# A change to a kernel

A Trainium2 kernel in raw Bass. Each change is traced through the code before it is run; then its result is given, and at the end why.

## The inputs

From the reference program:

~~~python
D_MODEL = 1024
BATCH = 1
SEQ = 256
DEPTH = 2
N_MIXERS = 2
N_CONV_LAYERS = (DEPTH + 1) // 2
N_ATTN_LAYERS = DEPTH // 2
D_FF = 2816
CONV_WIDTH = 31
DIFF_HEAD_DIM = 64
N_DIFF_HEADS = D_MODEL // (2 * DIFF_HEAD_DIM)
Q_BLOCK = 128
EPS = 1e-6
kernel_name = "hybrid_conformer_conv_diff_attn_macaron"
_drawn_inputs = setup_inputs
def setup_inputs(seed: int = 0) -> dict:
    key = jax.random.key(seed)
    ks = jax.random.split(key, 24)
    D, F, W, H, d = D_MODEL, D_FF, CONV_WIDTH, N_DIFF_HEADS, DIFF_HEAD_DIM
    NC, NA = N_CONV_LAYERS, N_ATTN_LAYERS
    nrm = lambda k, shape, s: jax.random.normal(k, shape, jnp.float32) * s
    gain = lambda k, shape: 1.0 + nrm(k, shape, 0.02)
    return {
        "x": nrm(ks[0], (BATCH, SEQ, D), 1.0),
        "ffn_norm": gain(ks[1], (DEPTH, 2, D)),
        "ffn_w_in": nrm(ks[2], (DEPTH, 2, D, 2 * F), D ** -0.5),
        "ffn_w_out": nrm(ks[3], (DEPTH, 2, F, D), F ** -0.5),
        "mix_norm": gain(ks[4], (DEPTH, D)),
        "conv_w_in": nrm(ks[5], (NC, D, 2 * D), D ** -0.5),
        "conv_b_in": nrm(ks[6], (NC, 2 * D), 0.02),
        "conv_dw": nrm(ks[7], (NC, W, D), W ** -0.5),
        "conv_dw_b": nrm(ks[8], (NC, D), 0.02),
        "conv_ln_g": gain(ks[9], (NC, D)),
        "conv_ln_b": nrm(ks[10], (NC, D), 0.02),
        "conv_w_out": nrm(ks[11], (NC, D, D), D ** -0.5),
        "conv_b_out": nrm(ks[12], (NC, D), 0.02),
        "attn_w_qkv": nrm(ks[13], (NA, D, 3 * D), D ** -0.5),
        "attn_q_norm": gain(ks[14], (NA, d)),
        "attn_k_norm": gain(ks[15], (NA, d)),
        "attn_lq1": nrm(ks[16], (NA, d), 0.1),
        "attn_lk1": nrm(ks[17], (NA, d), 0.1),
        "attn_lq2": nrm(ks[18], (NA, d), 0.1),
        "attn_lk2": nrm(ks[19], (NA, d), 0.1),
        "attn_subln_g": gain(ks[20], (NA, 2 * d)),
        "attn_w_out": nrm(ks[21], (NA, D, D), D ** -0.5),
    }
def setup_inputs(seed=0):
    import zlib
    import numpy as np
    out = dict(_drawn_inputs(seed))
    spreads = {}
    factors = {'ffn_norm': 3.373,
     'mix_norm': 2.917,
     'conv_b_in': 3.73,
     'conv_ln_g': 3.484,
     'conv_ln_b': 3.742,
     'attn_q_norm': 7.459,
     'attn_k_norm': 7.827,
     'attn_subln_g': 6.488}
    for name, (base, spread) in spreads.items():
        noise = np.random.default_rng([zlib.crc32(name.encode()), seed]).standard_normal(out[name].shape)
        drawn = base * np.exp(spread * noise) if base else spread * noise
        out[name] = __import__('jax').numpy.asarray(drawn.astype(out[name].dtype))
    for name, factor in factors.items():
        out[name] = (out[name] * factor).astype(out[name].dtype)
    return out
~~~

## The kernel

This version passes the check below. Parts that the changes do not touch are left out, as marked.

~~~python
import math
from contextlib import ExitStack
import numpy as np
import concourse.bass as bass
from concourse import mybir
ALU = mybir.AluOpType
ACT = mybir.ActivationFunctionType
F32 = mybir.dt.float32
F32R = mybir.dt.float32r
AX_X = mybir.AxisListType.X
P = 128
D = 1024
T = 256
TT = T // P
KT = D // P
F = 2816
W = 31
PAD = W - 1
H = 8
DH = 64
EPS = 1e-6
DEPTH = 2
LAMBDA_INIT = 0.8 - 0.6 * math.exp(-0.3 * 1)
HUGE = 3e38
FAR = 1e36
CH = 256
FCH = F // CH
BANK = 512
UNIT = 2048
HALF = UNIT // 2
RAW = 3
RING = 6
AHEAD = 4
MIX = 7552
VK = 3
ROWS = W + 3
PC = 64
GROUPS = (D - VK * P) // PC
SHIFTS = 16
LAG = SHIFTS - 1
HALVES = 2 * GROUPS
HALF_COLS = SHIFTS * PC
DIAG_RING = 4
STAGES = [("ffn", 0, 0, FCH), ("conv", 0, 0, 2 * D // BANK), ("ffn", 0, 1, FCH),
          ("ffn", 1, 0, FCH), ("attn", 1, 0, 3 * D // BANK), ("ffn", 1, 1, FCH)]
SECOND = {"ffn": FCH, "conv": KT // 2, "attn": KT // 2}
UNIT0, CHUNK0, OUT0, FFN0 = [], [], [], []
_u = _c = _o = _f = 0
for _kind, _, _, _chunks in STAGES:
# ... lines 50 to 57 left out
UNITS = _u
CONV, ATTN = 1, 4
POWERS = [("turn", 0, 0), ("turn", 1, 0), ("ln", 0, 0), ("turn", 2, 0), ("turn", 3, 0), ("turn", 4, 0)] \
    + [("qk", m, t) for m in range(4) for t in range(TT)] \
    + [("out", g, t) for g in range(2) for t in range(TT)] + [("turn", 5, 0)]
POWER_AT = {key: n for n, key in enumerate(POWERS)}
GROUP = 4
QKV_CHUNKS = [0, 2, 4, 1, 3, 5]
Q_OR_K = [0, 1, 3, 4]
STEPS = H * TT
EARLY = 4
TAPS_DONE = [VK * W - EARLY - 2, VK * W - EARLY - 1, VK * W]
def trunk(nc, x, ffn_norm, mix_norm, conv_b_in, conv_b_out,
          attn_q_norm, attn_k_norm, attn_lq1, attn_lk1, attn_lq2, attn_lk2, attn_subln_g,
          shape_consts, conv_table, conv_diags, units, out):
    with ExitStack() as ctx:
        def sb(name, shape, dt=F32):
            return ctx.enter_context(nc.sbuf_tensor(name, shape, dt))
        def sem(name):
            return ctx.enter_context(nc.semaphore(name))
        raw = [sb(f"raw{i}", [P, UNIT]) for i in range(RAW)]
        w_hi = [sb(f"w_hi{i}", [P, UNIT], F32R) for i in range(RING)]
        w_lo = [sb(f"w_lo{i}", [P, UNIT], F32R) for i in range(RING)]
        xs = sb("xs", [P, TT, D])
        xg = sb("xg", [P, TT, D])
        gain = sb("gain", [P, 2, D])
        a_hi = sb("a_hi", [P, KT, T], F32R)
        a_lo = sb("a_lo", [P, KT, T], F32R)
        h_hi = sb("h_hi", [P, 2, 2, T], F32R)
        h_lo = sb("h_lo", [P, 2, 2, T], F32R)
        hs = sb("hs", [P, 2, TT, CH])
        hid, sil = hs[:, 0, :, :], hs[:, 1, :, :]
        consts = sb("consts", [P, P + 2 * P])
        ident = consts[:, 0:P]
        dist = consts[:, P:3 * P]
        ss = sb("ss", [P, 6, TT, 2])
        rstd = sb("rstd", [P, 6, TT])
        msq = sb("msq", [P, 6, TT])
# ... lines 96 to 99 left out
        acc = ctx.enter_context(nc.psum_tensor("acc", [P, 4, BANK], F32))
        pg = ctx.enter_context(nc.psum_tensor("pg", [P, 2, BANK], F32))
        pt = ctx.enter_context(nc.psum_tensor("pt", [P, 2, BANK], F32))
# ... lines 103 to 110 left out
        cv = mix[:, at:at + KT * T].rearrange("p (k n) -> p k n", k=KT)
# ... lines 112 to 127 left out
        at += 1
        assert at <= MIX
        b_in = xg
        at = 0
        qT = mix[:, at:at + H * T].rearrange("p (h n) -> p h n", h=H)
        at += H * T
        kT = mix[:, at:at + H * T].rearrange("p (h n) -> p h n", h=H)
# ... lines 135 to 159 left out
        raw_ready = [sem(f"raw_ready{i}") for i in range(RAW)]
        hi_done = sem("hi_done")
        lo_done = sem("lo_done")
        unit_begun = sem("unit_begun")
        x_loaded = [sem(f"x_loaded{t}") for t in range(TT)]
        consts_loaded = sem("consts_loaded")
        gain0_loaded = sem("gain0_loaded")
        gain_loaded = [sem("gain_loaded0"), sem("gain_loaded1")]
        x_ready = sem("x_ready")
        xg_ready = sem("xg_ready")
        turned = sem("turned")
        a_hi_done = sem("a_hi_done")
        a_lo_done = sem("a_lo_done")
# ... lines 173 to 178 left out
        chunk_out = sem("chunk_out")
        hid_turned = sem("hid_turned")
        h_hi_done = sem("h_hi_done")
# ... lines 182 to 225 left out
        block = ctx.enter_context(nc.Block())
        def sums(g):
            return acc[:, 2 + g % 2, 0:P]
        def by_parity(j):
            return (pg, pt)[j // 2][:, j % 2, :].rearrange("p (i n) -> p i n", i=2)
        @block.sync
        def _(sp):
            def load(n):
                if n >= RAW:
                    sp.wait_ge(lo_done, 2 * (n - RAW + 1))
                sp.dma_start(raw[n % RAW][:, :], units[n]).then_inc(raw_ready[n % RAW], 16)
            for t in range(TT):
                sp.dma_start(xs[:, t, :], x[0, t * P:(t + 1) * P, :]).then_inc(x_loaded[t], 16)
            for n in range(UNITS):
                load(n)
            for half in range(2):
                for t in range(TT):
                    sp.wait_ge(x_ready, 4 * 5 + 2 * half + t + 1)
                    sp.dma_start(out[0, t * P:(t + 1) * P, half * BANK:(half + 1) * BANK],
                                 xs[:, t, half * BANK:(half + 1) * BANK]).then_inc(out_stored, 16)
            sp.wait_ge(out_stored, 16 * 4)
        @block.gpsimd
        def _(pool):
            gains = [ffn_norm[0, 0], mix_norm[0], ffn_norm[0, 1], ffn_norm[1, 0], mix_norm[1], ffn_norm[1, 1]]
            def load_gain(n):
                pool.dma_start(gain[:, n % 2, :], gains[n].partition_broadcast(P)).then_inc(gain_loaded[n % 2], 16)
# ... lines 252 to 259 left out
            for n, (kind, a, t) in enumerate(POWERS):
# ... lines 261 to 268 left out
                pool.wait_ge(mean_done, n + 1)
                nc.gpsimd.tensor_tensor(dst, src, exponent[:, 0:src.shape[-1]], ALU.pow).then_inc(power_done, 1)
                if kind == "turn" and a == 0:
                    pool.wait_ge(hi_done, 2 * 8)
                    load_gain(1)
                    pool.dma_start(table, conv_table).then_inc(table_loaded, 16)
                    pool.dma_start(b_out, conv_b_out[0].partition_broadcast(P)).then_inc(b_out_loaded, 16)
                if kind == "turn" and a < 4:
                    pool.wait_ge(xg_ready, 4 * (a + 1))
                    load_gain(a + 2)
                if kind == "turn" and a == 0:
                    for h in range(DIAG_RING):
# ... lines 281 to 295 left out
        def _(pe):
            def unit_ready(n, i=0):
                pe.wait_ge(lo_done, 2 * (n + 1) + i * 2 * RING)
# ... lines 299 to 307 left out
                    if ends is not None:
                        mm.then_inc(ends, 1)
            def first_unit(n, part, banks, hooks={}, i=0, norm=None):
                if n:
                    unit_ready(n, i)
                else:
                    pe.wait_ge(lo_done, 1)
                hi, lo = w_hi[n % RING], w_lo[n % RING]
                pieces = [(k, t) for k in range(4) for t in range(TT)]
                if norm is not None:
                    pieces.sort(key=lambda piece: piece[1])
                for j, (k, t) in enumerate(pieces):
                    if j in hooks:
                        hooks[j]()
                    if norm is not None and k == 0:
                        pe.wait_ge(a_lo_done, 4 * norm + 2 * part + t + 1)
                    if n == 0 and j == 2:
                        unit_ready(n)
                    kt = 4 * part + k
                    cols = slice(k * BANK, (k + 1) * BANK)
                    tok = slice(t * P, (t + 1) * P)
                    end = kt == KT - 1
                    products([banks[t]], a_hi[:, kt, tok], a_lo[:, kt, tok], [(hi[:, cols], lo[:, cols])],
                             kt == 0, end, j == 0, chunk_done if end else None)
            def second_unit(s, n, left, first, last, hooks={}, i=0, by_tile=False):
                unit_ready(n, i)
                hi, lo = w_hi[n % RING], w_lo[n % RING]
                def part(k, t, halves, end, begins):
                    s_hi, s_lo = left(k)
                    tok = slice(t * P, (t + 1) * P)
                    moves = [(hi[:, k * D + h * BANK:k * D + (h + 1) * BANK],
                              lo[:, k * D + h * BANK:k * D + (h + 1) * BANK]) for h in halves]
                    products([acc[:, 2 * t + h, :] for h in halves], s_hi[:, tok], s_lo[:, tok], moves,
                             first and k == 0, end, begins, acc_done if end else None)
                if last:
                    for h in range(2):
                        for t in range(TT):
                            if h == t == 1 and s + 1 < len(STAGES):
                                turn(s + 1, 0, 0)
                            for k in range(2):
                                part(k, t, (h,), k == 1, h == t == k == 0)
                else:
                    pieces = [(k, t) for k in range(2) for t in range(TT)]
                    if by_tile:
                        pieces.sort(key=lambda piece: piece[1])
                    for j, (k, t) in enumerate(pieces):
                        if j in hooks:
                            hooks[j]()
                        part(k, t, (0, 1), False, j == 0)
            def turn(r, half, t):
                pe.wait_ge(xg_ready, 4 * r + 2 * half + t + 1)
                if half:
                    pe.wait_ge(a_lo_done, 4 * r + t + 1)
                for k in range(4):
                    mm = pe.transpose(pt[:, t, k * P:(k + 1) * P],
                                      xg[:, t, half * BANK + k * P:half * BANK + (k + 1) * P], ident)
                mm.then_inc(turned, 1)
            def enter(s, banks):
                turn(s, 0, 1)
                first_unit(UNIT0[s], 0, banks, {5: lambda: turn(s, 1, 0), 6: lambda: turn(s, 1, 1)}, norm=s)
                first_unit(UNIT0[s] + 1, 1, banks, norm=s)
            def ffn(s):
                f, u, o0 = FFN0[s], UNIT0[s], OUT0[s]
                banks = [pg[:, t, :] for t in range(TT)]
                banks0 = [acc[:, 2 * t, :] for t in range(TT)]
                def turn_hidden(c, i=0):
                    pe.wait_ge(chunk_out, 2 * (o0 + c + 1) + i * 4)
                    for k in range(2):
                        for t in range(TT):
                            mm = pe.transpose(pt[:, 0, (2 * k + t) * P:(2 * k + t + 1) * P],
                                              hid[:, t, k * P:(k + 1) * P], ident)
                    mm.then_inc(hid_turned, 1)
                def hidden_ready(c, i=0):
                    pe.wait_ge(h_lo_done, FCH * f + c + 1 + i * 2)
                def left(slot):
                    return lambda k: (h_hi[:, slot, k, :], h_lo[:, slot, k, :])
                enter(s, banks0)
                def chunk(c, b, i, first):
                    if c > 1:
                        pe.wait_ge(chunk_out, 2 * (o0 + c) + i * 4)
                    n = u + 2 + 3 * (c - 1)
                    first_unit(n, 0, banks, {4: lambda: turn_hidden(c - 1, 0)} if first else {}, i)
                    first_unit(n + 1, 1, banks, {}, i)
                    hidden_ready(c - 1, i)
                    second_unit(s, n + 2, left((c - 1) % 2), first, False, {2: lambda: turn_hidden(c, i)}, i)
                chunk(1, 1, 0, True)
                chunk(2, 0, 0, False)
                with pe.Fori(0, (FCH - 3) // 2) as i:
                    chunk(3, 1, i, False)
                    chunk(4, 0, i, False)
                hidden_ready(FCH - 1)
                second_unit(s, u + 32, left((FCH - 1) % 2), False, True)
            def a_left(w):
                return lambda k: (a_hi[:, 2 * w + k, :], a_lo[:, 2 * w + k, :])
# ... lines 402 to 478 left out
            def attn(s):
# ... lines 480 to 580 left out
                second_unit(s, u + 14, a_left(2), False, False,
                            {1: lambda: turn_o(1, 1), 2: lambda: pe.wait_ge(o_lo_done, 4)}, by_tile=True)
                second_unit(s, u + 15, a_left(3), False, True)
            pe.wait_ge(consts_loaded, 16)
            turn(0, 0, 0)
            for s, (kind, _, _, _) in enumerate(STAGES):
                {"ffn": ffn, "conv": conv, "attn": attn}[kind](s)
        @block.scalar
        def _(act):
            def round_half(n, half, i=0):
                if half == 0:
                    act.wait_ge(raw_ready[n % RAW], 16 * (n // RAW + 1) + i * (16 * RING // RAW))
                    if n >= RING:
                        act.wait_ge(unit_begun, n - RING + 2 + i * RING)
                cols = slice(half * HALF, (half + 1) * HALF)
                nc.scalar.copy(w_hi[n % RING][:, cols], raw[n % RAW][:, cols]).then_inc(hi_done, 1)
            def tick(n, i=0, mid=None):
                if n + AHEAD < UNITS:
                    round_half(n + AHEAD, 0, i)
                if mid is not None:
                    mid()
                if n + AHEAD < UNITS:
                    round_half(n + AHEAD, 1, i)
            def turn(r, half, t):
                act.wait_ge(turned, 4 * r + 2 * half + t + 1)
                nc.scalar.copy(a_hi[:, 4 * half:4 * half + 4, t * P:(t + 1) * P],
                               pt[:, t, :].rearrange("p (k n) -> p k n", k=4)).then_inc(a_hi_done, 1)
            def square(r, half, t):
                if r == 0:
                    act.wait_ge(x_loaded[t], 16)
                else:
                    act.wait_ge(x_ready, 4 * (r - 1) + 2 * half + t + 1)
                if 4 * r + 2 * half + t >= 2:
                    act.wait_ge(ss_done, 4 * r + 2 * half + t - 1)
                nc.scalar.activation(junk[:, t, :], xs[:, t, half * BANK:(half + 1) * BANK], ACT.Square,
                                     accum_out=ss[:, r, t, half:half + 1]).then_inc(ss_done, 1)
            def enter(s):
                n = UNIT0[s] + AHEAD
                for half in range(2):
                    for t in range(TT):
                        turn(s, half, t)
                    for t in range(TT):
                        square(s, half, t)
                    round_half(n, half)
            def ffn(s):
                f, u, c0 = FFN0[s], UNIT0[s], CHUNK0[s]
                def gate(c, i=0):
                    for t in range(TT):
                        act.wait_ge(chunk_done, 2 * (c0 + c) + t + 1 + i * 4)
                        src = pg[:, t, 0:CH] if c else acc[:, 2 * t, 0:CH]
                        nc.scalar.activation(sil[:, t, :], src, ACT.Silu,
                                             scale=rstd[:, s, t:t + 1]).then_inc(silu_done, 1)
                def hidden(c, i=0):
                    act.wait_ge(hid_turned, FCH * f + c + 1 + i * 2)
                    nc.scalar.copy(h_hi[:, c % 2, :, :].rearrange("p k n -> p (k n)"), pt[:, 0, :]).then_inc(h_hi_done, 1)
                if s == 0:
                    for half in range(2):
                        for t in range(TT):
                            square(s, half, t)
                    for t in range(TT):
                        turn(s, 0, t)
                    for n in range(3):
                        round_half(n, 0)
                        round_half(n, 1)
                    for t in range(TT):
                        turn(s, 1, t)
                    round_half(3, 0)
                    round_half(3, 1)
                    tick(u)
                else:
                    enter(s)
                if s:
                    tick(u + 1)
                act.wait_ge(power_done, POWER_AT["turn", s, 0] + 1)
                gate(0)
                if s == 0:
                    tick(u + 1)
                tick(u + 2, 0, lambda: hidden(0))
                def chunk(c, i, skip_first):
                    n = u + 2 + 3 * (c - 1)
                    if not skip_first:
                        tick(n, i)
                    tick(n + 1, i)
                    gate(c, i)
                    tick(n + 2, i, lambda: hidden(c, i))
                chunk(1, 0, True)
                chunk(2, 0, False)
                peel = s == len(STAGES) - 1
                with act.Fori(0, (FCH - 3) // 2 - peel) as i:
                    chunk(3, i, False)
                    chunk(4, i, False)
                if peel:
                    chunk(FCH - 2, 0, False)
                    chunk(FCH - 1, 0, False)
                tick(u + 32)
            def conv(s):
                u, c0 = UNIT0[s], CHUNK0[s]
# ... lines 678 to 731 left out
            def attn(s):
# ... lines 733 to 757 left out
                def set_bias(h):
                    if h >= 2:
                        act.wait_ge(mx_done, 2 * h - 2)
                    nc.scalar.activation(bias[:, h % 2, :], dist, ACT.Copy, scale=-2.0 ** (-8.0 * (h + 1) / H)).then_inc(bias_set, 1)
# ... lines 762 to 797 left out
                tick(u + 1)
                act.wait_ge(lam_sum, 1)
                nc.scalar.activation(lsum, lsum, ACT.Exp).then_inc(lam_exp, 1)
                set_bias(0)
                set_bias(1)
                tick(u + 2)
                act.wait_ge(power_done, POWER_AT["turn", s, 0] + 1)
                take(0)
                tick(u + 3)
# ... lines 807 to 861 left out
                round_o(1, 1)
                tick(u + 14)
                tick(u + 15)
            act.dma_start(gain[:, 0, :], ffn_norm[0, 0].partition_broadcast(P)).then_inc(gain0_loaded, 16)
            act.dma_start(consts[:, :], shape_consts).then_inc(consts_loaded, 16)
            for s, (kind, _, _, _) in enumerate(STAGES):
                {"ffn": ffn, "conv": conv, "attn": attn}[kind](s)
        @block.vector
        def _(dve):
# ... lines 871 to 875 left out
            def power_ready(*key):
                dve.wait_ge(power_done, POWER_AT[key] + 1)
            def rest_half(n, half, i=0):
                dve.wait_ge(hi_done, 2 * n + half + 1 + i * 2 * RING)
                cols = slice(half * HALF, (half + 1) * HALF)
                nc.vector.tensor_tensor(w_lo[n % RING][:, cols], raw[n % RAW][:, cols],
                                        w_hi[n % RING][:, cols].bitcast(F32), ALU.subtract).then_inc(lo_done, 1)
            def tick(n, i=0, mid=None):
                if n + AHEAD < UNITS:
                    rest_half(n + AHEAD, 0, i)
                if mid is not None:
                    mid()
                if n + AHEAD < UNITS:
                    rest_half(n + AHEAD, 1, i)
            def update(r, half, t, scale):
                cols = slice(half * BANK, (half + 1) * BANK)
                dve.wait_ge(acc_done, 4 * (r - 1) + 2 * half + t + 1)
                nc.vector.scalar_tensor_tensor(out=xs[:, t, cols], in0=acc[:, 2 * t + half, :], scalar=scale,
                                               in1=xs[:, t, cols], op0=ALU.mult, op1=ALU.add).then_inc(x_ready, 1)
            def times_gain(r, half, t):
                cols = slice(half * BANK, (half + 1) * BANK)
                if r:
                    dve.wait_ge(x_ready, 4 * (r - 1) + 2 * half + t + 1)
                    dve.wait_ge(gain_loaded[r % 2], 16 * ((r + 1) // 2))
                else:
                    dve.wait_ge(x_loaded[t], 16)
                    dve.wait_ge(gain0_loaded, 16)
                nc.vector.tensor_tensor(xg[:, t, cols], xs[:, t, cols], gain[:, r % 2, cols], ALU.mult).then_inc(xg_ready, 1)
            def turn_rest(r, half, t):
                dve.wait_ge(a_hi_done, 4 * r + 2 * half + t + 1)
                dst = (slice(None), slice(4 * half, 4 * half + 4), slice(t * P, (t + 1) * P))
                nc.vector.tensor_tensor(a_lo[dst], pt[:, t, :].rearrange("p (k n) -> p k n", k=4),
                                        a_hi[dst].bitcast(F32), ALU.subtract).then_inc(a_lo_done, 1)
            def token_factors(r):
                dve.wait_ge(ss_done, 4 * (r + 1))
                link(nc.vector.tensor_tensor(msq[:, r, :], ss[:, r, :, 0], ss[:, r, :, 1], ALU.add))
                nc.vector.tensor_scalar(msq[:, r, :], msq[:, r, :], 1.0 / D, EPS, ALU.mult, ALU.add).then_inc(mean_done, 1)
            def enter(s, scale):
                if s == 0:
                    for half in range(2):
                        for t in range(TT):
                            times_gain(s, half, t)
                    for t in range(TT):
                        turn_rest(s, 0, t)
                    for n in range(3):
                        rest_half(n, 0)
                        rest_half(n, 1)
                    for t in range(TT):
                        turn_rest(s, 1, t)
                    token_factors(s)
                    rest_half(3, 0)
                    rest_half(3, 1)
# ... lines 928 to 940 left out
                token_factors(s)
                rest_half(n, 1)
            def ffn(s):
                f, u, c0 = FFN0[s], UNIT0[s], CHUNK0[s]
                def gated(c, i=0):
                    for t in range(TT):
                        dve.wait_ge(silu_done, 2 * (FCH * f + c) + t + 1 + i * 4)
                        src = pg[:, t, CH:2 * CH] if c else acc[:, 2 * t, CH:2 * CH]
                        nc.vector.scalar_tensor_tensor(out=hid[:, t, :], in0=src,
                                                       scalar=rstd[:, s, t:t + 1], in1=sil[:, t, :],
                                                       op0=ALU.mult, op1=ALU.mult).then_inc(chunk_out, 1)
                def hidden(c, i=0):
                    dve.wait_ge(h_hi_done, FCH * f + c + 1 + i * 2)
                    nc.vector.tensor_tensor(h_lo[:, c % 2, :, :].rearrange("p k n -> p (k n)"), pt[:, 0, :],
                                            h_hi[:, c % 2, :, :].rearrange("p k n -> p (k n)").bitcast(F32),
                                            ALU.subtract).then_inc(h_lo_done, 1)
                if s:
                    tick(u + 1)
                power_ready("turn", s, 0)
                gated(0)
                if s == 0:
                    tick(u + 1)
                tick(u + 2, 0, lambda: hidden(0))
                def chunk(c, i, skip_first):
                    n = u + 2 + 3 * (c - 1)
                    if not skip_first:
                        tick(n, i)
                    tick(n + 1, i)
                    gated(c, i)
                    tick(n + 2, i, lambda: hidden(c, i))
                chunk(1, 0, True)
                chunk(2, 0, False)
                peel = s == len(STAGES) - 1
                with dve.Fori(0, (FCH - 3) // 2 - peel) as i:
                    chunk(3, i, False)
                    chunk(4, i, False)
                if peel:
                    chunk(FCH - 2, 0, False)
                    chunk(FCH - 1, 0, False)
                tick(u + 32)
            def conv(s):
                u, c0 = UNIT0[s], CHUNK0[s]
# ... lines 983 to 1185 left out
NAMES = ["x", "ffn_norm", "mix_norm", "conv_b_in", "conv_b_out", "attn_q_norm", "attn_k_norm", "attn_lq1",
# ... lines 1187 to 1195 left out
    for s, (kind, layer, which, chunks) in enumerate(STAGES):
# ... lines 1197 to 1220 left out
def kernel(**inputs):
# ... lines 1222 to 1224 left out
    arrays, args = {}, []
    for name in NAMES:
        a = np.ascontiguousarray(inputs[name])
        arrays[f"in_{name}"] = a
        args.append(nc.dram_tensor(f"in_{name}", a.shape, mybir.dt.from_np(a.dtype), kind="ExternalInput").ap())
    away = np.arange(P)[:, None] + P - np.arange(2 * P)[None, :]
    consts = np.concatenate([np.eye(P), np.where(away < 0, FAR, away)], axis=1).astype(np.float32)
    arrays["in_consts"] = consts
    args.append(nc.dram_tensor("in_consts", consts.shape, F32, kind="ExternalInput").ap())
    table, spread = conv_layouts(*(np.asarray(inputs[n])[0] for n in ("conv_dw", "conv_dw_b", "conv_ln_g", "conv_ln_b")))
    for name, a in (("in_conv_table", table), ("in_conv_diags", spread)):
        arrays[name] = a
        args.append(nc.dram_tensor(name, a.shape, mybir.dt.from_np(a.dtype), kind="ExternalInput").ap())
# ... lines 1238 to 1240 left out
    args.append(nc.dram_tensor("in_units", a.shape, F32, kind="ExternalInput").ap())
    y = nc.dram_tensor("out_y", (1, T, D), F32, kind="ExternalOutput").ap()
# ... lines 1243 to 1245 left out
~~~

## The check

Each version is built for the chip and then run in the instruction-level simulator with its race detector on. The run must end, and the outputs must be finite and agree with the reference within bounds. A version can fail by a data race, a semaphore race, a deadlock, NaN or inf, wrong values, a read of memory that it has not written, or a refusal by the build. The simulator fills memory that was never written with NaN and refuses most reads of bytes that still belong to an earlier tile.

## Change 1, to the kernel above

~~~diff
--- before.py
+++ after.py
@@ -31,6 +31,8 @@
 RAW = 3
 RING = 6
 AHEAD = 4
+PIECED = 2
+WARM = (7, 4)
 MIX = 7552
 VK = 3
 ROWS = W + 3
@@ -69,7 +71,7 @@
 TAPS_DONE = [VK * W - EARLY - 2, VK * W - EARLY - 1, VK * W]
 def trunk(nc, x, ffn_norm, mix_norm, conv_b_in, conv_b_out,
           attn_q_norm, attn_k_norm, attn_lq1, attn_lk1, attn_lq2, attn_lk2, attn_subln_g,
-          shape_consts, conv_table, conv_diags, units, out):
+          shape_first, shape_dist, conv_table, conv_diags, units, out):
     with ExitStack() as ctx:
         def sb(name, shape, dt=F32):
             return ctx.enter_context(nc.sbuf_tensor(name, shape, dt))
@@ -87,9 +89,10 @@
         h_lo = sb("h_lo", [P, 2, 2, T], F32R)
         hs = sb("hs", [P, 2, TT, CH])
         hid, sil = hs[:, 0, :, :], hs[:, 1, :, :]
-        consts = sb("consts", [P, P + 2 * P])
-        ident = consts[:, 0:P]
-        dist = consts[:, P:3 * P]
+        first = sb("first", [P, P + KT])
+        ident = first[:, 0:P]
+        gain0 = first[:, P:P + KT]
+        dist = sb("dist", [P, 2 * P])[:, :]
         ss = sb("ss", [P, 6, TT, 2])
         rstd = sb("rstd", [P, 6, TT])
         msq = sb("msq", [P, 6, TT])
@@ -128,6 +131,7 @@
         at += 1
         assert at <= MIX
         b_in = xg
+        hT = cv[:, 0:2, :]
         at = 0
         qT = mix[:, at:at + H * T].rearrange("p (h n) -> p h n", h=H)
         at += H * T
@@ -161,9 +165,15 @@
         hi_done = sem("hi_done")
         lo_done = sem("lo_done")
         unit_begun = sem("unit_begun")
-        x_loaded = [sem(f"x_loaded{t}") for t in range(TT)]
-        consts_loaded = sem("consts_loaded")
-        gain0_loaded = sem("gain0_loaded")
+        x_loaded = [[sem(f"x_loaded{half}{t}") for t in range(TT)] for half in range(2)]
+        first_loaded = sem("first_loaded")
+        dist_loaded = sem("dist_loaded")
+        warm_set = sem("warm_set")
+        quarter_ready = [sem(f"quarter_ready{n}") for n in range(PIECED)]
+        even_hi_done = sem("even_hi_done")
+        even_lo_done = sem("even_lo_done")
+        tile_hi_done = sem("tile_hi_done")
+        tile_lo_done = sem("tile_lo_done")
         gain_loaded = [sem("gain_loaded0"), sem("gain_loaded1")]
         x_ready = sem("x_ready")
         xg_ready = sem("xg_ready")
@@ -234,9 +244,23 @@
                 if n >= RAW:
                     sp.wait_ge(lo_done, 2 * (n - RAW + 1))
                 sp.dma_start(raw[n % RAW][:, :], units[n]).then_inc(raw_ready[n % RAW], 16)
-            for t in range(TT):
-                sp.dma_start(xs[:, t, :], x[0, t * P:(t + 1) * P, :]).then_inc(x_loaded[t], 16)
-            for n in range(UNITS):
+            def load_quarter(n, k):
+                cols = slice(k * BANK, (k + 1) * BANK)
+                sp.dma_start(raw[n][:, cols], units[n][:, cols]).then_inc(quarter_ready[n], 16)
+            def load_x(half, t):
+                cols = slice(half * BANK, (half + 1) * BANK)
+                sp.dma_start(xs[:, t, cols], x[0, t * P:(t + 1) * P, cols]).then_inc(x_loaded[half][t], 16)
+            load_x(0, 0)
+            load_quarter(0, 0)
+            load_quarter(0, 1)
+            load_x(0, 1)
+            load_quarter(0, 2)
+            load_quarter(0, 3)
+            load_x(1, 0)
+            load_x(1, 1)
+            for k in range(4):
+                load_quarter(1, k)
+            for n in range(PIECED, UNITS):
                 load(n)
             for half in range(2):
                 for t in range(TT):
@@ -271,10 +295,12 @@
                 if kind == "turn" and a == 0:
                     pool.wait_ge(hi_done, 2 * 8)
                     load_gain(1)
+                    pool.dma_start(dist[:, :], shape_dist).then_inc(dist_loaded, 16)
                     pool.dma_start(table, conv_table).then_inc(table_loaded, 16)
                     pool.dma_start(b_out, conv_b_out[0].partition_broadcast(P)).then_inc(b_out_loaded, 16)
                 if kind == "turn" and a < 4:
-                    pool.wait_ge(xg_ready, 4 * (a + 1))
+                    if a:
+                        pool.wait_ge(xg_ready, 4 * a)
                     load_gain(a + 2)
                 if kind == "turn" and a == 0:
                     for h in range(DIAG_RING):
@@ -308,21 +334,30 @@
                     if ends is not None:
                         mm.then_inc(ends, 1)
             def first_unit(n, part, banks, hooks={}, i=0, norm=None):
-                if n:
+                early = norm == 0
+                if n >= 4:
                     unit_ready(n, i)
-                else:
-                    pe.wait_ge(lo_done, 1)
                 hi, lo = w_hi[n % RING], w_lo[n % RING]
                 pieces = [(k, t) for k in range(4) for t in range(TT)]
-                if norm is not None:
+                if early:
+                    pieces.sort(key=lambda piece: (piece[0] // 2, piece[1]))
+                elif norm is not None:
                     pieces.sort(key=lambda piece: piece[1])
                 for j, (k, t) in enumerate(pieces):
                     if j in hooks:
                         hooks[j]()
-                    if norm is not None and k == 0:
+                    if early:
+                        block = 2 * part + t
+                        if k == 3:
+                            pe.wait_ge(a_lo_done, block + 1)
+                        else:
+                            pe.wait_ge(tile_lo_done, 3 * block + k + 1)
+                    elif norm is not None and k == 0:
                         pe.wait_ge(a_lo_done, 4 * norm + 2 * part + t + 1)
-                    if n == 0 and j == 2:
-                        unit_ready(n)
+                    if early and k % 2 == 0:
+                        pe.wait_ge(even_lo_done, 2 * n + k // 2 + 1)
+                    elif n < 4:
+                        pe.wait_ge(lo_done, 2 * n + k // 2 + 1)
                     kt = 4 * part + k
                     cols = slice(k * BANK, (k + 1) * BANK)
                     tok = slice(t * P, (t + 1) * P)
@@ -355,14 +390,26 @@
                             hooks[j]()
                         part(k, t, (0, 1), False, j == 0)
             def turn(r, half, t):
-                pe.wait_ge(xg_ready, 4 * r + 2 * half + t + 1)
+                if r:
+                    pe.wait_ge(xg_ready, 4 * (r - 1) + 2 * half + t + 1)
+                else:
+                    pe.wait_ge(x_loaded[half][t], 16)
                 if half:
                     pe.wait_ge(a_lo_done, 4 * r + t + 1)
                 for k in range(4):
                     mm = pe.transpose(pt[:, t, k * P:(k + 1) * P],
-                                      xg[:, t, half * BANK + k * P:half * BANK + (k + 1) * P], ident)
+                                      (xg if r else xs)[:, t, half * BANK + k * P:half * BANK + (k + 1) * P], ident)
                 mm.then_inc(turned, 1)
+            def warm_up(count):
+                for _ in range(count):
+                    pe.matmul(pg[:, 0, :], h_hi[:, 0, 0, 0:P], h_hi[:, 0, :, :].rearrange("p k n -> p (k n)"),
+                              start=True, stop=True)
             def enter(s, banks):
+                if s == 0:
+                    first_unit(0, 0, banks, {2: lambda: turn(0, 0, 1), 4: lambda: turn(0, 1, 0)}, norm=0)
+                    turn(0, 1, 1)
+                    first_unit(1, 1, banks, norm=0)
+                    return
                 turn(s, 0, 1)
                 first_unit(UNIT0[s], 0, banks, {5: lambda: turn(s, 1, 0), 6: lambda: turn(s, 1, 1)}, norm=s)
                 first_unit(UNIT0[s] + 1, 1, banks, norm=s)
@@ -370,8 +417,9 @@
                 f, u, o0 = FFN0[s], UNIT0[s], OUT0[s]
                 banks = [pg[:, t, :] for t in range(TT)]
                 banks0 = [acc[:, 2 * t, :] for t in range(TT)]
-                def turn_hidden(c, i=0):
-                    pe.wait_ge(chunk_out, 2 * (o0 + c + 1) + i * 4)
+                def turn_last():
+                    c = FCH - 1
+                    pe.wait_ge(chunk_out, 2 * (o0 + c + 1))
                     for k in range(2):
                         for t in range(TT):
                             mm = pe.transpose(pt[:, 0, (2 * k + t) * P:(2 * k + t + 1) * P],
@@ -382,19 +430,21 @@
                 def left(slot):
                     return lambda k: (h_hi[:, slot, k, :], h_lo[:, slot, k, :])
                 enter(s, banks0)
-                def chunk(c, b, i, first):
+                def chunk(c, i, first, last=False):
                     if c > 1:
                         pe.wait_ge(chunk_out, 2 * (o0 + c) + i * 4)
                     n = u + 2 + 3 * (c - 1)
-                    first_unit(n, 0, banks, {4: lambda: turn_hidden(c - 1, 0)} if first else {}, i)
+                    first_unit(n, 0, banks, {}, i)
                     first_unit(n + 1, 1, banks, {}, i)
                     hidden_ready(c - 1, i)
-                    second_unit(s, n + 2, left((c - 1) % 2), first, False, {2: lambda: turn_hidden(c, i)}, i)
-                chunk(1, 1, 0, True)
-                chunk(2, 0, 0, False)
-                with pe.Fori(0, (FCH - 3) // 2) as i:
-                    chunk(3, 1, i, False)
-                    chunk(4, 0, i, False)
+                    second_unit(s, n + 2, left((c - 1) % 2), first, False, {2: turn_last} if last else {}, i)
+                chunk(1, 0, True)
+                chunk(2, 0, False)
+                with pe.Fori(0, (FCH - 3) // 2 - 1) as i:
+                    chunk(3, i, False)
+                    chunk(4, i, False)
+                chunk(FCH - 2, 0, False)
+                chunk(FCH - 1, 0, False, True)
                 hidden_ready(FCH - 1)
                 second_unit(s, u + 32, left((FCH - 1) % 2), False, True)
             def a_left(w):
@@ -581,15 +631,18 @@
                 second_unit(s, u + 14, a_left(2), False, False,
                             {1: lambda: turn_o(1, 1), 2: lambda: pe.wait_ge(o_lo_done, 4)}, by_tile=True)
                 second_unit(s, u + 15, a_left(3), False, True)
-            pe.wait_ge(consts_loaded, 16)
+            pe.wait_ge(warm_set, 1)
+            warm_up(WARM[0])
+            pe.wait_ge(first_loaded, 16)
             turn(0, 0, 0)
+            warm_up(WARM[1])
             for s, (kind, _, _, _) in enumerate(STAGES):
                 {"ffn": ffn, "conv": conv, "attn": attn}[kind](s)
         @block.scalar
         def _(act):
             def round_half(n, half, i=0):
                 if half == 0:
-                    act.wait_ge(raw_ready[n % RAW], 16 * (n // RAW + 1) + i * (16 * RING // RAW))
+                    act.wait_ge(raw_ready[n % RAW], 16 * (n // RAW + (n % RAW >= PIECED)) + i * (16 * RING // RAW))
                     if n >= RING:
                         act.wait_ge(unit_begun, n - RING + 2 + i * RING)
                 cols = slice(half * HALF, (half + 1) * HALF)
@@ -607,7 +660,7 @@
                                pt[:, t, :].rearrange("p (k n) -> p k n", k=4)).then_inc(a_hi_done, 1)
             def square(r, half, t):
                 if r == 0:
-                    act.wait_ge(x_loaded[t], 16)
+                    act.wait_ge(x_loaded[half][t], 16)
                 else:
                     act.wait_ge(x_ready, 4 * (r - 1) + 2 * half + t + 1)
                 if 4 * r + 2 * half + t >= 2:
@@ -630,20 +683,41 @@
                         src = pg[:, t, 0:CH] if c else acc[:, 2 * t, 0:CH]
                         nc.scalar.activation(sil[:, t, :], src, ACT.Silu,
                                              scale=rstd[:, s, t:t + 1]).then_inc(silu_done, 1)
-                def hidden(c, i=0):
+                def hidden(c, i=0, last=False):
                     act.wait_ge(hid_turned, FCH * f + c + 1 + i * 2)
-                    nc.scalar.copy(h_hi[:, c % 2, :, :].rearrange("p k n -> p (k n)"), pt[:, 0, :]).then_inc(h_hi_done, 1)
+                    nc.scalar.copy(h_hi[:, c % 2, :, :].rearrange("p k n -> p (k n)"),
+                                   pt[:, 0, :] if last else hT.rearrange("p k n -> p (k n)")).then_inc(h_hi_done, 1)
                 if s == 0:
+                    def tile(half, t, k):
+                        act.wait_ge(turned, 2 * half + t + 1)
+                        kt = 4 * half + k
+                        nc.scalar.activation(a_hi[:, kt, t * P:(t + 1) * P], pt[:, t, k * P:(k + 1) * P], ACT.Copy,
+                                             scale=gain0[:, kt:kt + 1]).then_inc(a_hi_done if k == 3 else tile_hi_done, 1)
+                    def quarter(n, k):
+                        act.wait_ge(quarter_ready[n], 16 * (k + 1))
+                        cols = slice(k * BANK, (k + 1) * BANK)
+                        nc.scalar.copy(w_hi[n][:, cols], raw[n][:, cols]).then_inc(hi_done if k % 2 else even_hi_done, 1)
+                    act.wait_ge(first_loaded, 16)
+                    tile(0, 0, 0)
+                    quarter(0, 0)
+                    tile(0, 0, 1)
+                    quarter(0, 1)
+                    tile(0, 0, 2)
+                    tile(0, 0, 3)
+                    for k in range(4):
+                        tile(0, 1, k)
+                    quarter(0, 2)
+                    quarter(0, 3)
+                    for t in range(TT):
+                        for k in range(4):
+                            tile(1, t, k)
+                    for k in range(4):
+                        quarter(1, k)
+                    round_half(2, 0)
+                    round_half(2, 1)
                     for half in range(2):
                         for t in range(TT):
                             square(s, half, t)
-                    for t in range(TT):
-                        turn(s, 0, t)
-                    for n in range(3):
-                        round_half(n, 0)
-                        round_half(n, 1)
-                    for t in range(TT):
-                        turn(s, 1, t)
                     round_half(3, 0)
                     round_half(3, 1)
                     tick(u)
@@ -656,22 +730,20 @@
                 if s == 0:
                     tick(u + 1)
                 tick(u + 2, 0, lambda: hidden(0))
-                def chunk(c, i, skip_first):
+                def chunk(c, i, skip_first, last=False):
                     n = u + 2 + 3 * (c - 1)
                     if not skip_first:
                         tick(n, i)
                     tick(n + 1, i)
                     gate(c, i)
-                    tick(n + 2, i, lambda: hidden(c, i))
+                    tick(n + 2, i, lambda: hidden(c, i, last))
                 chunk(1, 0, True)
                 chunk(2, 0, False)
-                peel = s == len(STAGES) - 1
-                with act.Fori(0, (FCH - 3) // 2 - peel) as i:
+                with act.Fori(0, (FCH - 3) // 2 - 1) as i:
                     chunk(3, i, False)
                     chunk(4, i, False)
-                if peel:
-                    chunk(FCH - 2, 0, False)
-                    chunk(FCH - 1, 0, False)
+                chunk(FCH - 2, 0, False)
+                chunk(FCH - 1, 0, False, True)
                 tick(u + 32)
             def conv(s):
                 u, c0 = UNIT0[s], CHUNK0[s]
@@ -798,6 +870,7 @@
                 tick(u + 1)
                 act.wait_ge(lam_sum, 1)
                 nc.scalar.activation(lsum, lsum, ACT.Exp).then_inc(lam_exp, 1)
+                act.wait_ge(dist_loaded, 16)
                 set_bias(0)
                 set_bias(1)
                 tick(u + 2)
@@ -862,8 +935,7 @@
                 round_o(1, 1)
                 tick(u + 14)
                 tick(u + 15)
-            act.dma_start(gain[:, 0, :], ffn_norm[0, 0].partition_broadcast(P)).then_inc(gain0_loaded, 16)
-            act.dma_start(consts[:, :], shape_consts).then_inc(consts_loaded, 16)
+            act.dma_start(first[:, :], shape_first).then_inc(first_loaded, 16)
             for s, (kind, _, _, _) in enumerate(STAGES):
                 {"ffn": ffn, "conv": conv, "attn": attn}[kind](s)
         @block.vector
@@ -894,12 +966,8 @@
                                                in1=xs[:, t, cols], op0=ALU.mult, op1=ALU.add).then_inc(x_ready, 1)
             def times_gain(r, half, t):
                 cols = slice(half * BANK, (half + 1) * BANK)
-                if r:
-                    dve.wait_ge(x_ready, 4 * (r - 1) + 2 * half + t + 1)
-                    dve.wait_ge(gain_loaded[r % 2], 16 * ((r + 1) // 2))
-                else:
-                    dve.wait_ge(x_loaded[t], 16)
-                    dve.wait_ge(gain0_loaded, 16)
+                dve.wait_ge(x_ready, 4 * (r - 1) + 2 * half + t + 1)
+                dve.wait_ge(gain_loaded[r % 2], 16 * ((r + 1) // 2))
                 nc.vector.tensor_tensor(xg[:, t, cols], xs[:, t, cols], gain[:, r % 2, cols], ALU.mult).then_inc(xg_ready, 1)
             def turn_rest(r, half, t):
                 dve.wait_ge(a_hi_done, 4 * r + 2 * half + t + 1)
@@ -912,16 +980,44 @@
                 nc.vector.tensor_scalar(msq[:, r, :], msq[:, r, :], 1.0 / D, EPS, ALU.mult, ALU.add).then_inc(mean_done, 1)
             def enter(s, scale):
                 if s == 0:
-                    for half in range(2):
-                        for t in range(TT):
-                            times_gain(s, half, t)
+                    def tile(half, t, k):
+                        block, kt = 2 * half + t, 4 * half + k
+                        if k == 3:
+                            dve.wait_ge(a_hi_done, block + 1)
+                        else:
+                            dve.wait_ge(tile_hi_done, 3 * block + k + 1)
+                        tok = slice(t * P, (t + 1) * P)
+                        nc.vector.scalar_tensor_tensor(out=a_lo[:, kt, tok], in0=pt[:, t, k * P:(k + 1) * P],
+                                                       scalar=gain0[:, kt:kt + 1], in1=a_hi[:, kt, tok].bitcast(F32),
+                                                       op0=ALU.mult, op1=ALU.subtract) \
+                            .then_inc(a_lo_done if k == 3 else tile_lo_done, 1)
+                    def quarter(n, k):
+                        if k % 2:
+                            dve.wait_ge(hi_done, 2 * n + k // 2 + 1)
+                        else:
+                            dve.wait_ge(even_hi_done, 2 * n + k // 2 + 1)
+                        cols = slice(k * BANK, (k + 1) * BANK)
+                        nc.vector.tensor_tensor(w_lo[n][:, cols], raw[n][:, cols], w_hi[n][:, cols].bitcast(F32),
+                                                ALU.subtract).then_inc(lo_done if k % 2 else even_lo_done, 1)
+                    nc.vector.memset(h_hi[:, 0, :, :].bitcast(F32), 1.0).then_inc(warm_set, 1)
+                    dve.wait_ge(first_loaded, 16)
+                    tile(0, 0, 0)
+                    quarter(0, 0)
+                    tile(0, 0, 1)
+                    quarter(0, 1)
+                    tile(0, 0, 2)
+                    tile(0, 0, 3)
+                    for k in range(4):
+                        tile(0, 1, k)
+                    quarter(0, 2)
+                    quarter(0, 3)
                     for t in range(TT):
-                        turn_rest(s, 0, t)
-                    for n in range(3):
-                        rest_half(n, 0)
-                        rest_half(n, 1)
-                    for t in range(TT):
-                        turn_rest(s, 1, t)
+                        for k in range(4):
+                            tile(1, t, k)
+                    for k in range(4):
+                        quarter(1, k)
+                    rest_half(2, 0)
+                    rest_half(2, 1)
                     token_factors(s)
                     rest_half(3, 0)
                     rest_half(3, 1)
@@ -941,7 +1037,7 @@
                 token_factors(s)
                 rest_half(n, 1)
             def ffn(s):
-                f, u, c0 = FFN0[s], UNIT0[s], CHUNK0[s]
+                f, u, c0, o0 = FFN0[s], UNIT0[s], CHUNK0[s], OUT0[s]
                 def gated(c, i=0):
                     for t in range(TT):
                         dve.wait_ge(silu_done, 2 * (FCH * f + c) + t + 1 + i * 4)
@@ -949,34 +1045,44 @@
                         nc.vector.scalar_tensor_tensor(out=hid[:, t, :], in0=src,
                                                        scalar=rstd[:, s, t:t + 1], in1=sil[:, t, :],
                                                        op0=ALU.mult, op1=ALU.mult).then_inc(chunk_out, 1)
-                def hidden(c, i=0):
+                def turn_hidden(c, i=0):
+                    dve.wait_ge(chunk_out, 2 * (o0 + c + 1) + i * 4)
+                    for a in range(4):
+                        for b in range(4):
+                            mm = nc.vector.transpose(
+                                hT[b * 32:(b + 1) * 32, :, :].rearrange("p k (t n) -> p k t n", t=TT)[:, :, :, a * 32:(a + 1) * 32],
+                                hid[a * 32:(a + 1) * 32, :, :].rearrange("p t (k n) -> p k t n", k=2)[:, :, :, b * 32:(b + 1) * 32])
+                    mm.then_inc(hid_turned, 1)
+                def hidden(c, i=0, last=False):
                     dve.wait_ge(h_hi_done, FCH * f + c + 1 + i * 2)
-                    nc.vector.tensor_tensor(h_lo[:, c % 2, :, :].rearrange("p k n -> p (k n)"), pt[:, 0, :],
+                    nc.vector.tensor_tensor(h_lo[:, c % 2, :, :].rearrange("p k n -> p (k n)"),
+                                            pt[:, 0, :] if last else hT.rearrange("p k n -> p (k n)"),
                                             h_hi[:, c % 2, :, :].rearrange("p k n -> p (k n)").bitcast(F32),
                                             ALU.subtract).then_inc(h_lo_done, 1)
                 if s:
                     tick(u + 1)
                 power_ready("turn", s, 0)
                 gated(0)
+                turn_hidden(0)
                 if s == 0:
                     tick(u + 1)
                 tick(u + 2, 0, lambda: hidden(0))
-                def chunk(c, i, skip_first):
+                def chunk(c, i, skip_first, last=False):
                     n = u + 2 + 3 * (c - 1)
                     if not skip_first:
                         tick(n, i)
                     tick(n + 1, i)
                     gated(c, i)
-                    tick(n + 2, i, lambda: hidden(c, i))
+                    if not last:
+                        turn_hidden(c, i)
+                    tick(n + 2, i, lambda: hidden(c, i, last))
                 chunk(1, 0, True)
                 chunk(2, 0, False)
-                peel = s == len(STAGES) - 1
-                with dve.Fori(0, (FCH - 3) // 2 - peel) as i:
+                with dve.Fori(0, (FCH - 3) // 2 - 1) as i:
                     chunk(3, i, False)
                     chunk(4, i, False)
-                if peel:
-                    chunk(FCH - 2, 0, False)
-                    chunk(FCH - 1, 0, False)
+                chunk(FCH - 2, 0, False)
+                chunk(FCH - 1, 0, False, True)
                 tick(u + 32)
             def conv(s):
                 u, c0 = UNIT0[s], CHUNK0[s]
@@ -1228,9 +1334,11 @@
         arrays[f"in_{name}"] = a
         args.append(nc.dram_tensor(f"in_{name}", a.shape, mybir.dt.from_np(a.dtype), kind="ExternalInput").ap())
     away = np.arange(P)[:, None] + P - np.arange(2 * P)[None, :]
-    consts = np.concatenate([np.eye(P), np.where(away < 0, FAR, away)], axis=1).astype(np.float32)
-    arrays["in_consts"] = consts
-    args.append(nc.dram_tensor("in_consts", consts.shape, F32, kind="ExternalInput").ap())
+    gain0 = np.asarray(inputs["ffn_norm"])[0, 0].reshape(KT, P).T
+    first = np.ascontiguousarray(np.concatenate([np.eye(P, dtype=np.float32), gain0], axis=1))
+    for name, a in (("in_first", first), ("in_dist", np.where(away < 0, FAR, away).astype(np.float32))):
+        arrays[name] = a
+        args.append(nc.dram_tensor(name, a.shape, F32, kind="ExternalInput").ap())
     table, spread = conv_layouts(*(np.asarray(inputs[n])[0] for n in ("conv_dw", "conv_dw_b", "conv_ln_g", "conv_ln_b")))
     for name, a in (("in_conv_table", table), ("in_conv_diags", spread)):
         arrays[name] = a
~~~

### Trace

1. Hunks in order.
 - Constants `PIECED = 2` and `WARM = (7, 4)`. `trunk` takes `shape_first` and `shape_dist`.
 - `consts` splits into `first` [P,136] and `dist` [P,256]. SBUF grows by 32 bytes per partition.
 - `hT = cv[:, 0:2, :]` is a new view inside `mix`.
 - Semaphores: `x_loaded[half][t]`, `first_loaded`, `dist_loaded`, `warm_set`, `quarter_ready[0..1]`, and even/tile counters for hi and lo.
 - SP: `x` arrives in four parts, units 0 and 1 as four quarters each, and `load(n)` starts at 2.
 - Pool: `dist` load, and the gain waits shift by one stage.
 - PE: `first_unit` waits per k, `turn` reads `xs` at r = 0, `warm_up` writes `pg[:, 0]`, and only chunk 10 is turned on PE.
 - ACT and DVE: per-tile and per-quarter prologue, hidden turn on DVE into `hT`, and loops of 3 trips with chunks 9 and 10 peeled.
 - Host: `in_first` and `in_dist`.

2. Gain slots. `times_gain` no longer runs for r = 0, so `xg_ready` reaches 4r after stage r. Pool at a = 1 waits 4 before gain 3 enters slot 1, which r = 1 read. At a = 0, gain 2 enters slot 0, which has no earlier reader. Stage r = 2 waits `gain_loaded[0]` for 16*(3//2) = 16, its first load. PE waits `4 * (r - 1) + 2 * half + t + 1`, which matches.

3. `raw_ready` counts. The wait is 16*(n//3 + (n%3>=2)): n=2 gives 16, n=3 gives 16 (the first load on that semaphore), n=4 gives 16, n=5 gives 32. A loop trip adds 32 for six units, two per slot. Slot reuse: `load(3)` waits `lo_done` 2, given by quarter (0,3). Quarters 0 to 2 precede it on DVE, a strict FIFO, and DVE waited for each ACT copy. The counts agree.

4. PE prologue by hand. For `norm == 0` the order of (k,t) is (0,0),(1,0),(0,1),(1,1),(2,0),(3,0),(2,1),(3,1).
 - j=0 needs `tile_lo_done` 1 and `even_lo_done` 1; j=1 needs `tile_lo_done` 2 and `lo_done` 1.
 - At j=2 the hook turns (0,1), giving `turned` 2, which ACT's `tile(0,1,k)` needs.
 - At j=4 `turn(0,1,0)` waits `a_lo_done` 1, set after tile (0,0,3), so bank `pt[:,0]` is free. `turn(0,1,1)` waits 2.
 - Unit 1 needs `even_lo_done` 3 and 4 and `lo_done` 3 and 4, given by `quarter(1,k)`.
 - ACT and DVE list tiles and quarters in the same order, and no cycle appears.

5. Do the four quarter loads of one unit meet distinct waits? SP issues `load_quarter(0, 0)`, `load_quarter(0, 1)`, later (0,2) and (0,3), with no wait among them. Each carries `.then_inc(quarter_ready[n], 16)` on the same semaphore. ACT uses intermediate values: `act.wait_ge(quarter_ready[n], 16 * (k + 1))`. At k=0 it waits for 16 while up to 64 increments are in flight. The Trainium skill's DMA page says a DMA's 16 counts come one per participating engine, that engines finish independently, and that two DMAs in flight sharing one semaphore let such a wait pass before the first has landed. For example, 12 engine counts from quarter 0 and 4 from quarter 1 make 16, while four engines' part of quarter 0 is missing.

6. Does anything else close that? `nc.scalar.copy(w_hi[n][:, cols], raw[n][:, cols])` follows directly. The wait before it in `tile(0,0,0)` is `turned`, which follows `x_loaded[0][0]` and `first_loaded`, not the quarters. The x loads between the quarters on SP have their own semaphores, and SP does not wait on them. Nothing orders quarter 1's increments after the wait for 16. The same holds at k=1 and k=2, and for unit 1. Only k=3, at 64, is sound. The unchanged loads are different: `raw_ready[n % RAW]` takes a second load only after `lo_done`, so one DMA per semaphore is in flight. This fault is present in the program's structure on every schedule.

7. PSUM reads in the prologue. ACT runs `tile(0,0,2)` then `tile(0,0,3)`, both reading bank `pt[:,0]`. DVE starts tile (0,0,2) after `tile_hi_done` 3, while ACT may be reading tile 3 from the same bank on all quadrants. The old `turn` copied the whole bank before `turn_rest` began. The Trainium skill's PSUM page counts two engines' reads of one bank as a collision. This is a second suspicion, possible by timing, and depends on the detector covering read against read.

8. Hidden turn on DVE. Does the block map come out right? Block (a,b) sends `hid[a*32+i, t, k*128+b*32+j]` to `hT[b*32+j, k, t*128+a*32+i]`, which is PE's old layout. Source bytes are ordered by the `chunk_out` wait. The last transpose increments `hid_turned`, in FIFO order. `hT` is overwritten for c+1 only after DVE's `hidden(c)`, which waited ACT's `h_hi_done`.

9. Could ACT overwrite `h_hi[c%2]` under PE? Its last reader is `second_unit` in chunk c-1. ACT has passed `gate(c)`, whose `chunk_done` comes later on PE. `hid_turned` gets ten DVE increments and one from PE per stage. PE's waits for `gated(10)`, which follows `turn_hidden(9)`, so that sharing is ordered.

10. Loops. Three trips cover chunks 3 to 8, then 9 and 10, on PE, ACT and DVE alike. The last `n + 2` is u+31, then u+32. `turn_last` waits `chunk_out` 2*(o0+11) and writes `pt[:, 0]`, as the last `hidden` reads.

11. Remaining new names. `warm_up` reads `h_hi[:, 0]` after `warm_set`, and all 512 columns are memset. Whether the builder accepts the F32 memset as a float32r operand is not shown. `gain0[p, kt]` equals `ffn_norm[kt*128+p]`, matching transposed partitions. `dist` is waited for before `set_bias(0)`. Unseen uses inside `conv` and `attn` are not guessed at.

12. Weighing. Counts, loops and the DVE turn hold. The four unordered DMAs on `quarter_ready`, with waits at 16, 32 and 48, are a fault on every schedule and sit at ACT's first weight copy. The shared `pt` bank is a possible second fault. A semaphore race report is the likeliest outcome. A pass would need the checker to treat same-queue DMA completions as ordered.

Verdict before the run: it fails with a semaphore race (chance of passing: 14 in 100).

### Result

The version failed with a semaphore race.

~~~text
SemaphoreRace: Activation (I-4300) waits for semaphore $113 quarter_ready0 >= 16, which can be met by SP (I-53) (incremented it to 16) and also by SP (I-57) (incremented it to 64): on hardware the wait may pass after either.
~~~

## Trying a fix

Step 5 found this fault: Activation (I-4300) is the wait in `quarter(0, 0)` for `quarter_ready0` >= 16, and SP's I-53 and I-57 are unordered loads sharing that count. Each quarter of both units needs its own semaphore, waited to 16, which keeps the loads overlapped.

~~~diff
--- before.py
+++ after.py
@@ -170,5 +170,5 @@
         dist_loaded = sem("dist_loaded")
         warm_set = sem("warm_set")
-        quarter_ready = [sem(f"quarter_ready{n}") for n in range(PIECED)]
+        quarter_ready = [[sem(f"quarter_ready{n}{k}") for k in range(4)] for n in range(PIECED)]
         even_hi_done = sem("even_hi_done")
         even_lo_done = sem("even_lo_done")
@@ -247,5 +247,5 @@
             def load_quarter(n, k):
                 cols = slice(k * BANK, (k + 1) * BANK)
-                sp.dma_start(raw[n][:, cols], units[n][:, cols]).then_inc(quarter_ready[n], 16)
+                sp.dma_start(raw[n][:, cols], units[n][:, cols]).then_inc(quarter_ready[n][k], 16)
             def load_x(half, t):
                 cols = slice(half * BANK, (half + 1) * BANK)
@@ -695,5 +695,5 @@
                                              scale=gain0[:, kt:kt + 1]).then_inc(a_hi_done if k == 3 else tile_hi_done, 1)
                     def quarter(n, k):
-                        act.wait_ge(quarter_ready[n], 16 * (k + 1))
+                        act.wait_ge(quarter_ready[n][k], 16)
                         cols = slice(k * BANK, (k + 1) * BANK)
                         nc.scalar.copy(w_hi[n][:, cols], raw[n][:, cols]).then_inc(hi_done if k % 2 else even_hi_done, 1)
~~~

Each of the eight semaphores now receives one DMA, so a wait for 16 can be met only by its own quarter. The patch adds six semaphores; of the 256 on the core some are reserved, and the failing one was $113, so room is likely. What remains is a fault that the early stop hid: the shared reads of `pt`, or a use of `mix` in left-out lines that meets `hT`. The printed counts agree, so a pass is more likely than not. Chance of passing: 77 in 100.

The patched version failed with a data race.

~~~text
PsumBankConflict: PSUM bank conflict (core 0): DVE READ(pt) and the earlier Activation READ(pt) both use PSUM bank 6, partitions 0-31, and nothing orders them: the earlier instruction is Activation instruction #7 and engine DVE is only synchronized with Activation instructions through #2. Two engines may not access one 2048-byte PSUM bank within the same 32-partition quadrant at the same time, reads included and whether or not their bytes overlap (here partitions 0-127 on Activation and 0-127 on DVE): the bank is one single-ported RAM per partition and the hardware does not arbitrate. On trn2 the NEFF runs to completion and NRT reports TRAINIUM_NC_ERROR_TYPE_PSUM_COLLISION (NRT_EXEC_COMPLETED_WITH_ERR, code 1004), a colliding read can return corrupted data and a colliding Activation or DVE write is mostly dropped; measured for every pairing of a PE write, an Activation read or write and a DVE read or write in one block, clean across quadrants and across banks. Order the two with a semaphore wait, or put them on different banks. (neuron-cc's scheduler fences such pairs, in a pass conc
~~~

### A second try, on top of the first

The first fault is gone; the second that step 7 suspected now shows. Bank 6 is `pt[:, 0]`, after four banks of `acc` and two of `pg`. ACT's four `tile(0, 0, k)` copies read that bank and depend on no DVE work. DVE's `tile(0, 0, k)` waits only for `tile_hi_done` at `3 * block + k + 1`, so ACT's later copies stay unordered with its read. DVE is synchronized through Activation #2, likely ACT's k = 0 copy, while #7 is likely its k = 3 copy. The message is cut at its end. The per-tile wait set this off; `turn_rest` had waited for the whole block. DVE must wait for ACT's last copy: `a_hi_done` at `block + 1`, for every k. Making ACT wait between tiles would couple both engines at each tile.

~~~diff
--- before.py
+++ after.py
@@ -983,8 +983,5 @@
                     def tile(half, t, k):
                         block, kt = 2 * half + t, 4 * half + k
-                        if k == 3:
-                            dve.wait_ge(a_hi_done, block + 1)
-                        else:
-                            dve.wait_ge(tile_hi_done, 3 * block + k + 1)
+                        dve.wait_ge(a_hi_done, block + 1)
                         tok = slice(t * P, (t + 1) * P)
                         nc.vector.scalar_tensor_tensor(out=a_lo[:, kt, tok], in0=pt[:, t, k * P:(k + 1) * P],
~~~

ACT's k = 3 copy completes after the other three, so all its reads of a bank precede DVE's. The next reuse passes through `a_lo_done`, PE's `turn` and `turned`, which orders DVE's reads before ACT's new ones. No cycle appears: ACT finishes block 0 and its two quarters without DVE, and DVE still feeds `tile_lo_done`. `tile_hi_done` keeps its increments without a waiter. The DVE turn into `hT` has not been reached yet and is the main risk. Chance of passing: 77 in 100.

The patched version passed the check.

The run confirms both repairs together; it was not on a chip. The two patches cure both faults, and the second gives up the overlap of ACT's and DVE's tiles within a block. `tile_hi_done` now has increments and no waiter, so it could go.

"depend on no DVE work" and "without DVE" are false: PE's first `turn` follows `pe.wait_ge(warm_set, 1)`, which DVE's memset meets. Nor is the `a_hi_done` wait a must: the message also offers different banks. And DVE's `tile` waited for `tile_hi_done` only at k below 3; at k = 3 it already waited for `a_hi_done`.

## Why change 1 failed

For the loads, the rule is in the first message and the Trainium skill's DMA page: engines finish independently, so two DMAs in flight on one semaphore let a wait below their total pass before the first has landed. Before the change each unit was one DMA, and `lo_done` held back the next on its semaphore.

For PSUM, the rule is in the second message: two engines may not access one bank in the same 32-partition quadrant at once, reads included. ACT's `turn` had copied the block in one instruction, and `turn_rest` waited for it.

On a chip both could do harm. A quarter has 128 partitions and by the DMA page spreads over 16 engines, so ACT could round stale bytes of `raw[n]` into the weights. Colliding reads of `pt` can return wrong data. No run on a chip is shown.

The trace in hindsight. The verdict was right, by steps 5 and 6. The first result settles the doubt left in step 12: the checker does not treat the increments of these same-queue loads on one semaphore as ordered.

Step 7's second suspicion was a real fault, hidden until the first was mended: the detector does cover read against read.

The patched version passed, so the loops, the counts and the DVE turn of steps 2, 3, 4 and 8 to 10 met no objection in the check. The pass also answers step 11's doubt about the F32 memset as a float32r operand, and no fault showed in the unseen lines of `conv` and `attn`.

To carry over. When one load is split into several DMAs issued back to back, check whether they share a semaphore and whether any wait asks for less than their full total. Such a wait does not say which piece has landed. When a PSUM copy is split too, check that no second engine reads or writes the same bank in the same 32-partition quadrant while the first still does.
